# A change to a kernel

A Trainium2 kernel in Tile for eight cores. Each change is traced through the code before it is run; then its result is given, and at the end why.

## The inputs

From the reference program:

~~~python
D_MODEL = 1024
BATCH = 1
SEQ = 1024
DEPTH = 1
CHUNK = 64
Q_BLOCK = 2 * CHUNK
D_MIX = D_MODEL
ATTN_HEADS = 8
HEAD_DIM = 64
D_ATTN = ATTN_HEADS * HEAD_DIM
D_CONV = D_MIX - D_ATTN
CONV_WIDTH = 3
N_EXPERTS = 32
TOP_K = 4
D_EXPERT = D_MODEL
SWIGLU_LIMIT = 7.0
SWIGLU_ALPHA = 1.702
MOE_BLOCK = 128
N_MOD = 6
EPS = 1e-6
SPLITS = (D_ATTN, 2 * D_ATTN, 3 * D_ATTN, 3 * D_ATTN + ATTN_HEADS,
          3 * D_ATTN + ATTN_HEADS + D_CONV, 3 * D_ATTN + ATTN_HEADS + 2 * D_CONV)
D_IN_PROJ = 3 * D_ATTN + ATTN_HEADS + 3 * D_CONV
kernel_name = "hybrid_fox_shortconv_moe_adaln"
_drawn_inputs = setup_float32
def setup_float32(seed: int = 0) -> dict:
    key = jax.random.key(0)
    ks = jax.random.split(key, 20)
    L, D = DEPTH, D_MODEL
    nrm = jax.random.normal
    return {
        "x": nrm(ks[0], (BATCH, SEQ, D), jnp.float32),
        "c": nrm(ks[1], (BATCH, D), jnp.float32),
        "w_ada": nrm(ks[2], (L, D, N_MOD * D), jnp.float32) * (0.5 * D ** -0.5),
        "b_ada": nrm(ks[3], (L, N_MOD * D), jnp.float32) * 0.01,
        "norm1_w": 1.0 + 0.1 * nrm(ks[4], (L, D), jnp.float32),
        "w_in": nrm(ks[5], (L, D, D_IN_PROJ), jnp.float32) * D ** -0.5,
        "b_forget": 3.0 + 0.5 * nrm(ks[6], (L, ATTN_HEADS), jnp.float32),
        "q_norm_w": 1.0 + 0.1 * nrm(ks[7], (L, HEAD_DIM), jnp.float32),
        "k_norm_w": 1.0 + 0.1 * nrm(ks[8], (L, HEAD_DIM), jnp.float32),
        "conv_w": nrm(ks[9], (L, CONV_WIDTH, D_CONV), jnp.float32) * CONV_WIDTH ** -0.5,
        "attn_out_norm_w": 1.0 + 0.1 * nrm(ks[10], (L, D_ATTN), jnp.float32),
        "conv_out_norm_w": 1.0 + 0.1 * nrm(ks[11], (L, D_CONV), jnp.float32),
        "w_out": nrm(ks[12], (L, D_MIX, D), jnp.float32) * D_MIX ** -0.5,
        "norm2_w": 1.0 + 0.1 * nrm(ks[13], (L, D), jnp.float32),
        "w_router": nrm(ks[14], (L, D, N_EXPERTS), jnp.float32) * D ** -0.5,
        "b_router": nrm(ks[15], (L, N_EXPERTS), jnp.float32) * 0.01,
        "w_gate_up": nrm(ks[16], (L, N_EXPERTS, D, 2 * D_EXPERT), jnp.float32) * D ** -0.5,
        "b_gate_up": nrm(ks[17], (L, N_EXPERTS, 2 * D_EXPERT), jnp.float32) * 0.01,
        "w_down": nrm(ks[18], (L, N_EXPERTS, D_EXPERT, D), jnp.float32) * D_EXPERT ** -0.5,
        "b_down": nrm(ks[19], (L, N_EXPERTS, D), jnp.float32) * 0.01,
    }
def setup_float32(seed=0):
    import zlib
    import numpy as np
    out = dict(_drawn_inputs(seed))
    spreads = {}
    factors = {'b_ada': 3.027,
     'q_norm_w': 3.563,
     'k_norm_w': 3.945,
     'b_router': 6.101,
     'b_gate_up': 29.273,
     'b_down': 35.677}
    for name, (base, spread) in spreads.items():
        noise = np.random.default_rng([zlib.crc32(name.encode()), seed]).standard_normal(out[name].shape)
        drawn = base * np.exp(spread * noise) if base else spread * noise
        out[name] = __import__('jax').numpy.asarray(drawn.astype(out[name].dtype))
    for name, factor in factors.items():
        out[name] = (out[name] * factor).astype(out[name].dtype)
    return out
def setup_inputs():
    return {k: jnp.asarray(v).astype(jnp.bfloat16) for k, v in setup_float32(0).items()}
~~~

## The kernel

This version passes the check below. Parts that the changes do not touch are left out, as marked.

~~~python
from contextlib import ExitStack
import concourse.bass as bass
from concourse import dve_ops, mybir
from concourse.kernels.custom_comms.mesh import (
    tile_mesh_allgather_device,
    tile_mesh_alltoall_device,
)
BF = mybir.dt.bfloat16
F32 = mybir.dt.float32
I32 = mybir.dt.int32
ACTF = mybir.ActivationFunctionType
OP = mybir.AluOpType
AX = mybir.AxisListType
ET = mybir.EngineType
RG = [list(range(8))]
EPS = 1e-6
M8 = ("core_a", "core_b", "hbm")
NBK = 3
CH = 128 * NBK
# ... lines 20 to 32 left out
def kernel(tc, ins, outs):
    nc = tc.nc
    V, S, G, T = nc.vector, nc.scalar, nc.gpsimd, nc.tensor
    out = outs[0]
    x = ins["x"]
    es = ExitStack()
    def dep(a, b):
        tc.add_manual_dep(
            a.ins, b.ins.name,
            mybir.DependencyInfo(mybir.DependencyClass.Sync, mybir.DependencyReason.DATA),
# ... lines 43 to 48 stand in the diff
        dp = es.enter_context(tc.tile_pool(name="dr", bufs=1, space=bass.MemoryType.DRAM))
        def ps(name, shape=(128, 512), dt=F32, bufs=8):
            return pp.tile(list(shape), dt, name=name, tag="ps", bufs=bufs)
        hg = dp.tile([1024, 1024], BF, name="hg")
        acc = dp.tile([1152, 1024], BF, name="acc")
        pW = tc.sbuf_pool(name="pW", bufs=1, side="right")
        pw = pW.__enter__()
        wout = pw.tile([128, 8, 1024], BF, name="wout")
        pO = tc.sbuf_pool(name="pO", bufs=1)
# ... lines 58 to 61 left out
        pA = tc.sbuf_pool(name="pA", bufs=1)
        pa = pA.__enter__()
        wada = pa.tile([128, 8, 768], BF, name="wada")
        xt = []
        def xload(t):
            xt.append(pa.tile([128, 1024], BF, name=f"x{t}", tag="xt", bufs=5))
# ... lines 68 to 72 left out
        vD = cp.tile([2, 64], BF, name="vD")
        def rows(dst, src, eng=nc.scalar):
# ... lines 75 to 83 left out
        ident = cp.tile([128, 128], BF, name="ident")
        G.memset(ident[:], 1.0)
        G.affine_select(out=ident[:], in_=ident[:], pattern=[[-1, 128]], compare_op=OP.is_equal, fill=0.0, base=0, channel_multiplier=1)
        ones = cp.tile([128, 128], BF, name="ones")
        V.memset(ones[:], 1.0)
        ones32 = cp.tile([128, 128], F32, name="ones32")
        V.memset(ones32[:], 1.0)
        u_inc = cp.tile([128, 128], F32, name="u_inc")
        G.memset(u_inc[:], 1.0)
        G.affine_select(out=u_inc[:], in_=u_inc[:], pattern=[[1, 128]], compare_op=OP.is_ge, fill=0.0, base=0, channel_multiplier=-1)
        mask_qk = cp.tile([128, 128], BF, name="mask_qk")
        G.memset(mask_qk[:], 0.0)
        G.affine_select(out=mask_qk[:], in_=mask_qk[:], pattern=[[-1, 128]], compare_op=OP.is_ge, fill=-30000.0, base=0, channel_multiplier=1)
        mask_kq = cp.tile([128, 128], BF, name="mask_kq")
        G.memset(mask_kq[:], 0.0)
        G.affine_select(out=mask_kq[:], in_=mask_kq[:], pattern=[[1, 128]], compare_op=OP.is_ge, fill=-30000.0, base=0, channel_multiplier=-1)
# ... lines 100 to 104 left out
        nident = cp.tile([128, 128], BF, name="nident")
        V.tensor_scalar(nident[:], ident[:], -1.0, None, OP.mult)
        sh1m = shift(1, "sh1m")
        sh2m = shift(2, "sh2m")
        xs1m = shift(-127, "xs1m")
        xs2m = shift(-126, "xs2m")
# ... lines 111 to 119 left out
        G.iota(iota_r[:], [[128, 8]], base=0, channel_multiplier=0, allow_small_or_imprecise_dtypes=True)
# ... lines 121 to 125 left out
        qkw = cp.tile([66, 1], F32, name="qkw")
        V.memset(qkw[:], 1.0)
        dump = cp.tile([128, 1], F32, name="dump")
        V.tensor_scalar(dump[:], iota_p[:], 1024.0, None, OP.add)
        nt_n = [0]
        def rsqrt(dst, src, n, scale):
            nt_n[0] += 1
# ... lines 133 to 146 stand in the diff
            d = cp.tile([m, n], F32, name=name)
            V.tensor_copy(out=d[:], in_=p[0:m, 0:n])
            return d
        cpz = ps("pc", (128, 8), BF)
        T.transpose(cpz[:], c8[:], ident[0:8, 0:8])
        sil = cp.tile([128, 8], BF, name="sil")
        ce = cp.tile([128, 8], F32, name="ce")
        S.activation(ce[:], cpz[:], ACTF.Exp, scale=-1.0)
        V.tensor_scalar(ce[:], ce[:], 1.0, None, OP.add)
        V.reciprocal(ce[:], ce[:])
        V.tensor_tensor(sil[:], cpz[:], ce[:], OP.mult)
        vtA = cols(vA[:], 14, 128, "vtA")
        mps = ps("mps", (128, 6))
        for j in range(6):
            for k in range(8):
                T.matmul(mps[:, j:j + 1], lhsT=wada[:, k, j * 128:(j + 1) * 128], rhs=sil[:, k:k + 1], start=(k == 0), stop=(k == 7), skip_group_check=True)
        modsh = cp.tile([128, 6], F32, name="modsh")
        V.tensor_tensor(modsh[:], mps[:], vtA[:, 8:14], OP.add)
        moda = cp.tile([128, 8, 6], F32, name="moda")
        tile_mesh_allgather_device(tc, moda[:], modsh[:], "R p f -> S p R f", replica_groups=RG)
        mod = moda[:].rearrange("p a b -> p (a b)")
        sh1, sc1, g1, sh2, sc2, g2 = (mod[:, 8 * i:8 * i + 8] for i in range(6))
# ... lines 169 to 179 stand in the diff
        rsqrt(rs[:], ss[:], 8, 1.0 / 1024)
        pid = nc.sync.partition_id()
# ... lines 182 to 185 left out
        bf_b = cp.tile([128, 1], BF, name="bf_b")
        nc.sync.dma_start(out=bf_b[:], in_=ins["b_forget"][:, :].broadcast_to([128, 1]))
        nc.sync.dma_start(out=vD[0:1, :], in_=ins["q_norm_w"][:, :])
        nc.sync.dma_start(out=vD[1:2, :], in_=ins["k_norm_w"][:, :])
        cwb = cp.tile([128, 3, 64], BF, name="cwb")
        for j in range(3):
            nc.sync.dma_start(out=cwb[:, j, :], in_=ins["conv_w"][0, j:j + 1, :].broadcast_to([128, 64]))
# ... lines 193 to 195 left out
        xown = pw.tile([128, 1024], BF, name="xown")
# ... lines 197 to 213 left out
        wgu, wdn = {}, {}
        def load_expert(e):
            g_ = wp.tile([128, 8, 2048], BF, name=f"wgu{e}", tag="wgu", bufs=2)
            d_ = wp.tile([128, 8, 1024], BF, name=f"wdn{e}", tag="wdn", bufs=2)
            wgu[e] = [g_[:, k, :] for k in range(8)]
            wdn[e] = [d_[:, k, :] for k in range(8)]
            load_slabs(e, range(8), range(8))
        def load_slabs(e, gk, dk):
            for k in gk:
                for h in range(2):
                    hs = slice(h * 1024, (h + 1) * 1024)
# ... lines 225 to 232 left out
        G.memset(zt[:], 0.0)
        for b in range(9):
            pf(acc[b * 128:(b + 1) * 128, :], zt[:])
        load_expert(1)
        a1 = cp.tile([128, 8], F32, name="a1")
        V.scalar_tensor_tensor(a1[:], sc1, 1.0, vtA[:, 0:8], OP.add, OP.mult)
        shb = po_.tile([128, 8, 128], BF, name="shb")
        G.tensor_copy(out=shb[:], in_=sh1.unsqueeze(2).broadcast_to([128, 8, 128]))
        for k in range(8):
            if k % 2:
                S.activation(wps[:, k, 0:385], wpj[:, k, 0:385], ACTF.Copy, scale=a1[:, k:k + 1])
            else:
                V.tensor_scalar(wps[:, k, 0:385], wpj[:, k, 0:385], a1[:, k:k + 1], None, OP.mult)
        pA.__exit__(None, None, None)
# ... lines 247 to 254 stand in the diff
            pv = ps("pv", (128, 2, 256))
            for t in range(2):
                tt = 2 * hh + t
                for k in range(8):
                    T.matmul(pv[:, t, 0:193], lhsT=xT[:, k, tt * 128:(tt + 1) * 128], rhs=wps[:, k, 0:193], start=(k == 0), stop=(k == 7), skip_group_check=True)
            if hh == 0:
                pbias = ps("pbias")
                for k in range(8):
                    T.matmul(pbias[:, 0:385], lhsT=shb[:, k, :], rhs=wpj[:, k, 0:385], start=(k == 0), stop=(k == 7))
# ... lines 264 to 308 stand in the diff
                for k in range(8):
# ... lines 310 to 404 stand in the diff
        V.scalar_tensor_tensor(a2[:], sc2, 1.0, vtB[:, 0:8], OP.add, OP.mult)
        bu1 = cp.tile([128, 64], F32, name="bu1")
        V.tensor_scalar(bu1[:], vtC[:, 0:64], 1.0, None, OP.add)
        def bcast(vec, pool, name):
            d = pw.tile([128, 8, 128], BF, name="bd", tag="bd", bufs=1)
            G.tensor_tensor(d[:], ident[:].unsqueeze(1).broadcast_to([128, 8, 128]), vec.unsqueeze(2).broadcast_to([128, 8, 128]), OP.mult)
            df = d[:].rearrange("p a b -> p (a b)")
            o = pool.tile([128, 1024], BF, name=name)
            for h in range(2):
                p = ps("pb")
                T.matmul(p[:], lhsT=ones[:], rhs=df[:, h * 512:(h + 1) * 512], start=True, stop=True)
                S.copy(o[:, h * 512:(h + 1) * 512], p[:])
            return o
        g1b = bcast(g1, pw, "g1b")
        a2b = bcast(a2[:], pw, "a2b")
        sh2b = bcast(sh2, pw, "sh2b")
        g2b = bcast(g2, cp, "g2b")
        wr2 = cp.tile([128, 8, 32], BF, name="wr2")
        G.tensor_tensor(wr2[:], wr[:], a2[:].unsqueeze(2).broadcast_to([128, 8, 32]), OP.mult)
        sh2k = pw.tile([128, 8, 128], BF, name="sh2k", tag="bd", bufs=1)
        G.tensor_copy(out=sh2k[:], in_=sh2.unsqueeze(2).broadcast_to([128, 8, 128]))
        prb = ps("prb", (128, 32))
        for k in range(8):
            T.matmul(prb[:], lhsT=sh2k[:, k, :], rhs=wr[:, k, :], start=(k == 0), stop=False)
# ... lines 429 to 434 stand in the diff
        wgu[2] = [pL3.tile([128, 2048], BF, name=f"wgu2_{k}")[:] for k in range(8)]
        load_slabs(2, range(8), ())
        pP = tc.sbuf_pool(name="post", bufs=1)
        pp_ = pP.__enter__()
# ... lines 439 to 477 stand in the diff
        rsqrt(r3[:], s3s[:], 1, 1.0 / 1024)
        plg = ps("plg", (128, 32))
        for k in range(8):
            T.matmul(plg[:], lhsT=h2T[:, k, :], rhs=wr2[:, k, :], start=(k == 0), stop=(k == 7))
        lg = cp.tile([128, 32], F32, name="lg")
        V.scalar_tensor_tensor(lg[:], plg[:], r3[:], rbias[:], OP.mult, OP.add)
        v8 = cp.tile([128, 8], F32, name="v8")
        V.max(v8[:], lg[:])
        V.tensor_copy(out=v4[:, 0:4], in_=v8[:, 0:4])
        nv1 = cp.tile([128, 1], F32, name="nv1")
        V.tensor_scalar(nv1[:], v8[:, 0:1], -1.0, None, OP.mult)
        lgr = cp.tile([128, 32], F32, name="lgr")
# ... lines 490 to 525 stand in the diff
        V.tensor_tensor_scan(inc[:].rearrange("p a b -> p (a b)"), segm[:].rearrange("p a b -> p (a b)"), tot[:].rearrange("p a b -> p (a b)"), 0.0, OP.mult, OP.add)
        cnt = cp.tile([128, 4 + 4 * NJ], F32, name="cnt")
        V.tensor_copy(out=cnt[:, 0:4], in_=inc[:, :, 7])
        for j in range(NJ):
            V.tensor_scalar(cnt[:, 4 + 4 * j:8 + 4 * j], cnt[:, 0:4], -float(CH * j), 1.0, OP.add, OP.max)
        cnti = cp.tile([128, 4 + 4 * NJ], I32, name="cnti")
        V.tensor_scalar(cnt[:, 4:4 + 4 * NJ], cnt[:, 4:4 + 4 * NJ], float(CH), None, OP.min)
        V.tensor_copy(out=cnti[:], in_=cnt[:])
        pos = cp.tile([128, 4, 8], F32, name="pos")
        V.tensor_tensor(pos[:], inc[:], tot[:], OP.subtract)
        V.tensor_tensor(pos[:], pos[:], wrec[:, :, 8:12].rearrange("p r e -> p e r"), OP.add)
        qf = cp.tile([128, 4, 8], BF, name="qf")
        bf = cp.tile([128, 4, 8], F32, name="bfk")
        bi = cp.tile([128, 4, 8], I32, name="bi")
        V.tensor_scalar(bi[:], pos[:], -63.5, 1.0 / 128, OP.add, OP.mult)
        V.tensor_copy(out=bf[:], in_=bi[:])
        V.scalar_tensor_tensor(qf[:], bf[:], -128.0, pos[:], OP.mult, OP.add)
        bfb = cp.tile([128, 4, 8], BF, name="bfb")
        V.tensor_scalar(bf[:], bf[:], 100.0, None, OP.add)
        V.scalar_tensor_tensor(bfb[:], wrec[:, :, 4:8].rearrange("p r e -> p e r"), -100.0, bf[:], OP.mult, OP.add)
# ... lines 546 to 548 left out
        V.tensor_copy(out=whi[:], in_=wkv)
# ... lines 550 to 556 stand in the diff
            V.tensor_tensor(asel, iota_9[:].unsqueeze(1).broadcast_to([128, 8, NB9]), bfb[:, e, :].unsqueeze(2).broadcast_to([128, 8, NB9]), OP.is_equal)
            V.tensor_scalar(vals[:, :, 0, :], asel, iota_p[:], None, OP.mult)
            for v, srcv in ((1, iota_r[:]), (2, whi[:, e, :]), (3, wlo[:, e, :])):
                V.tensor_tensor(vals[:, :, v, :], asel, srcv.unsqueeze(2).broadcast_to([128, 8, NB9]), OP.mult)
            pidx = ps("pidx", (128, 5, NB9))
            for r in range(8):
                T.matmul(pidx[:].rearrange("p a b -> p (a b)"), lhsT=oh[:, r, :], rhs=vals[:, r, :, :].rearrange("p a b -> p (a b)"), start=(r == 0), stop=(r == 7))
# ... lines 564 to 566 left out
            V.tensor_tensor(tok[:], tb[:, 0, :], tb[:, 1, :], OP.add)
            gi = cp.tile([128, NB9], I32, name=f"gidx{e}")
            V.tensor_copy(out=gi[:], in_=tok[:])
            rw = cp.tile([128, NB9], F32, name=f"roww{e}")
            V.tensor_tensor(rw[:], tb[:, 2, :], tb[:, 3, :], OP.add)
            sf = cp.tile([128, NB9], F32, name=f"sf{e}")
            V.tensor_scalar(sf[:], tb[:, 4, :], -1.0, 1.0, OP.mult, OP.add)
            si = cp.tile([128, NB9], I32, name=f"sidx{e}")
            V.scalar_tensor_tensor(si[:], sf[:], dump[:], tok[:], OP.mult, OP.add)
            gidx.append(gi)
            sidx.append(si)
            roww.append(rw)
        XTb = [mp.tile([128, 8, CH], BF, name=f"XT{i}") for i in range(2)]
        act = mp.tile([128, 8, CH], BF, name="act")
# ... lines 581 to 601 stand in the diff
                    S.copy(XT[:, :, b * 128:(b + 1) * 128], p[:])
        def regs(e, j):
            shp = []
            for eng, E in ((T, ET.PE), (S, ET.Activation), (V, ET.DVE)):
                ci = 4 + 4 * j + e
                v = nc.values_load(cnti[0:1, ci:ci + 1], engines=[E], min_val=1, max_val=CH, skip_runtime_bounds_check_because="the counts are clamped to 1..CH before they are stored")
                r = eng.shape_register(4 * j + e)
                eng.move_shape([r], [[(1, v)]])
                shp.append(r)
            return shp
        def gateup(e, shp, hr):
            rp, ra, rv = shp
            XT = XTb[e % 2]
            for h in hr:
                pg_ = ps("pgate")
                pu_ = ps("pup")
                for k in range(8):
                    T.matmul(pg_[:, 0:CH].shape_from_register(rp), lhsT=wgu[e][k][:, h * 128:(h + 1) * 128], rhs=XT[:, k, :].shape_from_register(rp), start=(k == 0), stop=(k == 7))
                for k in range(8):
                    T.matmul(pu_[:, 0:CH].shape_from_register(rp), lhsT=wgu[e][k][:, 1024 + h * 128:1024 + (h + 1) * 128], rhs=XT[:, k, :].shape_from_register(rp), start=(k == 0), stop=(k == 7))
                s_ = sb[h % 2]
                u_ = ub[h % 2]
                gc = 16 * e + h
                V.tensor_scalar(s_[:].shape_from_register(rv), pg_[:, 0:CH].shape_from_register(rv), vtC[:, gc:gc + 1], 7.0, OP.add, OP.min)
                S.activation(s_[:].shape_from_register(ra), s_[:].shape_from_register(ra), ACTF.Silu, scale=1.702)
                V.tensor_scalar(u_[:].shape_from_register(rv), pu_[:, 0:CH].shape_from_register(rv), bu1[:, gc + 8:gc + 9], -6.0, OP.add, OP.max)
                V.tensor_scalar(u_[:].shape_from_register(rv), u_[:].shape_from_register(rv), 8.0, None, OP.min)
                V.custom_op(dve_ops.TENSOR_MUL_SAT, out=act[:, h, :].shape_from_register(rv), in0=u_[:].shape_from_register(rv), in1=s_[:].shape_from_register(rv), s0=3e38, s1=-3e38)
        def down(e, shp):
            rp, ra, rv = shp
            for d in range(8):
                p = ps("pdn")
                for h in range(8):
                    T.matmul(p[:, 0:CH].shape_from_register(rp), lhsT=wdn[e][h][:, d * 128:(d + 1) * 128], rhs=act[:, h, :].shape_from_register(rp), start=(h == 0), stop=(h == 7))
                bd = 64 + 8 * e + d
                S.activation(yT[:, d, :].shape_from_register(ra), p[:, 0:CH].shape_from_register(ra), ACTF.Identity, bias=vtC[:, bd:bd + 1], scale=1.0 / 1.702)
        def scatter(e, j):
            for b in range(NBK):
                i = NBK * j + b
# ... lines 641 to 667 stand in the diff
                scatter(e, j)
            with tc.If(ctot > CH):
# ... lines 670 to 684 stand in the diff
        tile_mesh_allgather_device(tc, fin[:], ob[:], "R p f -> S p R f", replica_groups=RG)
        nc.sync.dma_start(out=out[0].rearrange("(r p) f -> p r f", p=128), in_=fin[:])
~~~

## The check

Each version is built for the chip and then run in the instruction-level simulator with its race detector on. The run must end, and the outputs must be finite and agree with the reference within bounds. A version can fail by a data race, a semaphore race, a deadlock, NaN or inf, wrong values, a read of memory that it has not written, or a refusal by the build. The simulator fills memory that was never written with NaN and refuses most reads of bytes that still belong to an earlier tile. Tile gives a tile its slot at its first write; tiles of one tag take their slots in the order in which the code first writes them, while other ready work may be reordered; a deadlock over slots is found when the kernel is built.

## Change 1, to the kernel above

~~~diff
--- before.py
+++ after.py
@@ -43,6 +43,7 @@
             reason="throttle",
         )
     with es:
+        es.enter_context(tc.manual_schedule())
         cp = es.enter_context(tc.sbuf_pool(name="const", bufs=1))
         wp = es.enter_context(tc.sbuf_pool(name="wts", bufs=1))
         pp = es.enter_context(tc.psum_pool(name="ps", bufs=1))
@@ -133,14 +134,15 @@
             i = nt_n[0]
             v = cp.tile([128, n], F32, name=f"nv_{i}")
             a = cp.tile([128, n], F32, name=f"na_{i}")
-            V.tensor_scalar(v[:], src, scale, EPS, OP.mult, OP.add)
-            V.tensor_scalar(a[:].bitcast(I32), v[:].bitcast(I32), 1, None, OP.logical_shift_right)
-            V.tensor_scalar(dst.bitcast(I32), a[:].bitcast(I32), -1.0, float(0x5F3759DF), OP.mult, OP.add)
-            for _ in range(3):
-                V.tensor_tensor(a[:], dst, dst, OP.mult)
-                V.tensor_tensor(a[:], a[:], v[:], OP.mult)
-                V.tensor_scalar(a[:], a[:], -0.5, 1.5, OP.mult, OP.add)
-                V.tensor_tensor(dst, dst, a[:], OP.mult)
+            V.tensor_scalar(v[:], src, 0.5 * scale, 0.5 * EPS, OP.mult, OP.add)
+            V.tensor_scalar(dst.bitcast(I32), v[:].bitcast(I32), -0.5, float(0x5F3759DF - 0x400000), OP.mult, OP.add)
+            for _ in range(2):
+                if n == 1:
+                    V.scalar_tensor_tensor(a[:], dst, v[:], dst, OP.mult, OP.mult)
+                else:
+                    V.tensor_tensor(a[:], dst, dst, OP.mult)
+                    V.tensor_tensor(a[:], a[:], v[:], OP.mult)
+                V.scalar_tensor_tensor(dst, a[:], 1.5, dst, OP.subtract, OP.mult)
         def cols(src, n, m, name):
             p = ps("pvec", (128, 128), BF)
             T.transpose(p[0:m, 0:n], src, ident[0:n, 0:n])
@@ -169,11 +171,14 @@
         ss = cp.tile([128, 8], F32, name="ss")
         rs = cp.tile([128, 8], F32, name="rs")
         for t in range(8):
-            junk = pa.tile([128, 1024], BF, name="junk", tag="junk", bufs=1)
-            S.activation(junk[:], xt[t][:], ACTF.Square, accum_out=ss[:, t:t + 1])
+            junk = pa.tile([128, 1024], BF, name="junk", tag=f"junk{t in (2, 4, 6)}", bufs=1)
             p = ps("pxt", (128, 8, 128), BF)
             for k in range(8):
                 T.transpose(p[:, k, :], xt[t][:, k * 128:(k + 1) * 128], ident[:])
+            if t in (2, 4, 6):
+                V.scalar_tensor_tensor(junk[:], xt[t][:], 1.0, xt[t][:], OP.mult, OP.mult, accum_out=ss[:, t:t + 1])
+            else:
+                S.activation(junk[:], xt[t][:], ACTF.Square, accum_out=ss[:, t:t + 1])
             V.tensor_copy(out=xT[:, :, t * 128:(t + 1) * 128], in_=p[:])
             if t < 3:
                 xload(t + 5)
@@ -247,8 +252,7 @@
         pB = tc.sbuf_pool(name="pB", bufs=1)
         pb = pB.__enter__()
         bias = pb.tile([128, 385], F32, name="bias")
-        qkv = [pb.tile([128, 8, 64], F32, name=f"qkv{i}", tag=f"at{i}") for i in range(3)]
-        zf = cp.tile([128, 8], F32, name="zf")
+        qkv = pb.tile([128, 8, 193], F32, name="qkv", tag="at")
         sq = pb.tile([128, 8, 128], BF, name="sq", tag="sq")
         ssq = cp.tile([128, 8, 2], F32, name="ssq")
         for hh in range(4):
@@ -264,45 +268,44 @@
                 S.copy(bias[:], pbias[:, 0:385])
             for t in range(2):
                 tt = 2 * hh + t
-                for i in range(3):
-                    V.scalar_tensor_tensor(qkv[i][:, tt, :], pv[:, t, 64 * i:64 * i + 64], rs[:, tt:tt + 1], bias[:, 64 * i:64 * i + 64], OP.mult, OP.add)
-                V.scalar_tensor_tensor(zf[:, tt:tt + 1], pv[:, t, 192:193], rs[:, tt:tt + 1], bias[:, 192:193], OP.mult, OP.add)
-            for i in range(2):
-                S.activation(sq[:, 2 * hh:2 * hh + 2, 64 * i:64 * i + 64], qkv[i][:, 2 * hh:2 * hh + 2, :], ACTF.Square)
+                V.scalar_tensor_tensor(qkv[:, tt, :], pv[:, t, 0:193], rs[:, tt:tt + 1], bias[:, 0:193], OP.mult, OP.add)
+            S.activation(sq[:, 2 * hh:2 * hh + 2, :], qkv[:, 2 * hh:2 * hh + 2, 0:128], ACTF.Square)
+            if hh:
+                hp = slice(2 * hh - 2, 2 * hh)
+                V.tensor_reduce(ssq[:, hp, :].rearrange("p a b -> p (a b)"), sq[:, hp, :].rearrange("p a (g d) -> p (a g) d", d=64), AX.X, OP.add)
+        zf = cp.tile([128, 8], F32, name="zf")
         lf = cp.tile([128, 8], F32, name="lf")
         za = cp.tile([128, 8], F32, name="za")
         bf32 = cp.tile([128, 1], F32, name="bf32")
-        G.tensor_copy(out=bf32[:], in_=bf_b[:])
-        V.tensor_scalar(zf[:], zf[:], bf32[:], None, OP.add)
+        V.tensor_copy(out=bf32[:], in_=bf_b[:])
+        V.tensor_scalar(zf[:], qkv[:, :, 192], bf32[:], None, OP.add)
         V.scalar_tensor_tensor(za[:], zf[:], -1.0, zf[:], OP.mult, OP.min)
         S.activation(za[:], za[:], ACTF.Exp)
         S.activation(za[:], za[:], ACTF.Ln, bias=1.0)
-        dmy = cp.tile([128, 1], F32, name="dmy")
-        S.activation(dmy[:], ones[:, 0:1], ACTF.Exp)
-        V.tensor_reduce(ssq[:].rearrange("p a b -> p (a b)"), sq[:].rearrange("p a (g d) -> p (a g) d", d=64), AX.X, OP.add)
+        hp = slice(6, 8)
+        V.tensor_reduce(ssq[:, hp, :].rearrange("p a b -> p (a b)"), sq[:, hp, :].rearrange("p a (g d) -> p (a g) d", d=64), AX.X, OP.add)
         rq = cp.tile([128, 8, 2], F32, name="rq")
         rsqrt(rq[:].rearrange("p a b -> p (a b)"), ssq[:].rearrange("p a b -> p (a b)"), 16, 1.0 / 64)
+        qtok = pb.tile([128, 8, 66], BF, name="qtok")
+        ktok = pb.tile([128, 8, 66], BF, name="ktok")
+        vaug = pb.tile([128, 8, 65], BF, name="vaug")
+        G.memset(qtok[:, :, 64:66], 1.0)
+        G.memset(vaug[:, :, 64:65], 1.0)
+        G.tensor_copy(out=vaug[:, :, 0:64], in_=qkv[:, :, 128:192])
+        vtD = cols(vD[:], 2, 64, "vtD")
+        V.tensor_scalar(qkw[0:64, :], vtD[:, 0:1], vtD[:, 1:2], 0.125, OP.mult, OP.mult)
+        V.tensor_tensor(qtok[:, :, 0:64], qkv[:, :, 0:64], rq[:, :, 0:1].broadcast_to([128, 8, 64]), OP.mult)
         V.scalar_tensor_tensor(lf[:], zf[:], 0.0, za[:], OP.min, OP.subtract)
         lfp = cp.tile([128, 8], F32, name="lfp")
         V.tensor_tensor_scan(lfp[:], ones32[:, 0:8], lf[:], 0.0, OP.mult, OP.add)
+        V.tensor_tensor(ktok[:, :, 0:64], qkv[:, :, 64:128], rq[:, :, 1:2].broadcast_to([128, 8, 64]), OP.mult)
         V.tensor_tensor(lfp[:], lfp[:], lf[:], OP.subtract)
-        qtok = pb.tile([128, 8, 66], BF, name="qtok")
-        ktok = pb.tile([128, 8, 66], BF, name="ktok")
-        G.memset(qtok[:, :, 64:66], 1.0)
-        V.tensor_tensor(ktok[:, :, 0:64], qkv[1][:], rq[:, :, 1:2].broadcast_to([128, 8, 64]), OP.mult)
-        V.tensor_tensor(qtok[:, :, 0:64], qkv[0][:], rq[:, :, 0:1].broadcast_to([128, 8, 64]), OP.mult)
-        pcum = ps("pcum", (128, 8))
-        T.matmul(pcum[:], lhsT=u_inc[:], rhs=lf[:], start=True, stop=False)
-        T.matmul(pcum[:], lhsT=ones32[:], rhs=lfp[:], start=False, stop=True)
         ncum = cp.tile([128, 8], F32, name="ncum")
-        V.tensor_scalar(ncum[:], pcum[:], -1.0, None, OP.mult)
-        V.tensor_copy(out=ktok[:, :, 64], in_=ncum[:])
-        V.tensor_tensor(ktok[:, :, 65], ncum[:], ktok[:, :, 64], OP.subtract)
-        vaug = pb.tile([128, 8, 65], BF, name="vaug")
-        G.memset(vaug[:, :, 64:65], 1.0)
-        G.tensor_copy(out=vaug[:, :, 0:64], in_=qkv[2][:])
+        dmy = cp.tile([128, 1], F32, name="dmy")
+        kaug = pb.tile([66, 1024], BF, name="kaug")
+        qaug = pb.tile([66, 1024], BF, name="qaug")
         cv = pb.tile([128, 8, 192], BF, name="cv")
-        for hh in range(4):
+        def conv_proj(hh):
             pv = ps("pc2", (128, 2, 256))
             for t in range(2):
                 tt = 2 * hh + t
@@ -310,95 +313,37 @@
                     T.matmul(pv[:, t, 0:192], lhsT=xT[:, k, tt * 128:(tt + 1) * 128], rhs=wps[:, k, 193:385], start=(k == 0), stop=(k == 7), skip_group_check=True)
             for t in range(2):
                 tt = 2 * hh + t
-                V.scalar_tensor_tensor(cv[:, tt, :], pv[:, t, 0:192], rs[:, tt:tt + 1], bias[:, 193:385], OP.mult, OP.add)
-        vtD = cols(vD[:], 2, 64, "vtD")
-        V.tensor_scalar(qkw[0:64, :], vtD[:, 0:1], vtD[:, 1:2], 0.125, OP.mult, OP.mult)
-        kaug = pb.tile([66, 1024], BF, name="kaug")
-        qaug = pb.tile([66, 1024], BF, name="qaug")
+                S.activation(cv[:, tt, :], pv[:, t, 0:192], ACTF.Copy, scale=rs[:, tt:tt + 1])
+        conv_proj(0)
+        conv_proj(1)
+        conv_proj(2)
+        S.activation(dmy[:], za[:, 0:1], ACTF.Exp)
         pq = ps("pq", (128, 8, 128), BF)
         for t in range(8):
             T.transpose(pq[0:66, t, :], qtok[:, t, :], ident[:])
+        pcum = ps("pcum", (128, 8))
+        T.matmul(pcum[:], lhsT=u_inc[:], rhs=lf[:], start=True, stop=False)
+        T.matmul(pcum[:], lhsT=ones32[:], rhs=lfp[:], start=False, stop=True)
+        V.tensor_scalar(ncum[:], pcum[:], -1.0, None, OP.mult)
+        V.tensor_copy(out=ktok[:, :, 64], in_=ncum[:])
+        V.tensor_tensor(ktok[:, :, 65], ncum[:], ktok[:, :, 64], OP.subtract)
+        pqf = pq[0:66].rearrange("p a b -> p (a b)")
+        V.tensor_scalar(qaug[:, 0:512], pqf[:, 0:512], qkw[:], None, OP.mult)
+        S.activation(qaug[:, 512:1024], pqf[:, 512:1024], ACTF.Copy, scale=qkw[:])
         pk = ps("pk", (128, 8, 128), BF)
+        pkf = pk[0:66].rearrange("p a b -> p (a b)")
         for t in range(8):
             T.transpose(pk[0:66, t, :], ktok[:, t, :], ident[:])
-        pqf = pq[0:66].rearrange("p a b -> p (a b)")
-        pkf = pk[0:66].rearrange("p a b -> p (a b)")
-        V.tensor_scalar(qaug[:, 0:512], pqf[:, 0:512], qkw[:], None, OP.mult)
-        S.copy(kaug[:, 0:512], pkf[:, 0:512])
-        S.activation(qaug[:, 512:1024], pqf[:, 512:1024], ACTF.Copy, scale=qkw[:])
-        V.tensor_copy(out=kaug[:, 512:1024], in_=pkf[:, 512:1024])
+        S.copy(kaug[:, 512:1024], pkf[:, 512:1024])
+        V.tensor_copy(out=kaug[:, 0:512], in_=pkf[:, 0:512])
         zc = pb.tile([128, 8, 64], BF, name="zc")
-        G.tensor_tensor(zc[:], cv[:, :, 64:128], cv[:, :, 128:192], OP.mult)
         zw = [pb.tile([128, 8, 64], BF, name=f"zw{j}") for j in range(3)]
-        for j in range(3):
-            G.tensor_tensor(zw[j][:], zc[:], cwb[:, j:j + 1, :].broadcast_to([128, 8, 64]), OP.mult)
-        m2 = cp.tile([128, 4, 2], F32, name="m2")
-        mx = cp.tile([128, 8], F32, name="mx")
-        dgm = pb.tile([128, 8, 128], BF, name="dgm", tag="sq")
-        dgmf = dgm[:].rearrange("p a b -> p (a b)")
-        pt = [pb.tile([128, 1024 - 128 * j], BF, name=f"pt{j}", tag=f"at{j}") for j in range(8)]
-        send = pb.tile([128, 8, 64], BF, name="send")
-        sendc = pb.tile([128, 8, 64], BF, name="sendc")
-        rec = pw.tile([128, 8, 64], BF, name="rec")
-        recc = pw.tile([128, 8, 64], BF, name="recc")
-        def pass1(i):
-            for c in range(i // 4 + 1):
-                w = min(512, (i + 1) * 128 - c * 512)
-                diag = (i // 4) == c
-                p = ps("ps1")
-                T.matmul(p[:, 0:w], lhsT=qaug[:, i * 128:(i + 1) * 128], rhs=kaug[:, c * 512:c * 512 + w], start=True, stop=not diag, skip_group_check=True)
-                if diag:
-                    T.matmul(p[:, w - 128:w], lhsT=ident[:], rhs=mask_qk[:], start=False, stop=True, skip_group_check=True)
-                V.tensor_reduce(mx[:, i:i + 1] if i < 4 else m2[:, i - 4, c:c + 1], p[:, 0:w], AX.X, OP.max)
-        def mkdiag(c):
-            hs = slice(4 * c, 4 * c + 4)
-            if c:
-                V.tensor_reduce(mx[:, hs], m2[:], AX.X, OP.max)
-            V.tensor_tensor(dgm[:, hs, :], nident[:].unsqueeze(1).broadcast_to([128, 4, 128]), mx[:, hs].unsqueeze(2).broadcast_to([128, 4, 128]), OP.mult)
-        def pass2(c):
-            for j in range(8):
-                q0 = max(j * 128, c * 512)
-                q1 = (c + 1) * 512
-                if q0 >= q1:
-                    continue
-                w = q1 - q0
-                p = ps("ps2")
-                diag = q0 == j * 128
-                T.matmul(p[:, 0:w], lhsT=kaug[0:64, j * 128:(j + 1) * 128], rhs=qaug[0:64, q0:q1], start=True, stop=False, skip_group_check=True)
-                T.matmul(p[:, 0:w], lhsT=ones[:], rhs=dgmf[:, q0:q1], start=False, stop=not diag, skip_group_check=True)
-                if diag:
-                    T.matmul(p[:, 0:128], lhsT=ident[:], rhs=mask_kq[:], start=False, stop=True, skip_group_check=True)
-                S.activation(pt[j][:, q0 - 128 * j:q1 - 128 * j], p[:, 0:w], ACTF.Exp, bias=ncum[:, j:j + 1])
-        def pvmm(c):
-            po = ps("po", (128, 4, 128))
-            for t in range(4):
-                i = 4 * c + t
-                for j in range(i + 1):
-                    T.matmul(po[:, t, 0:65], lhsT=pt[j][:, (i - j) * 128:(i - j + 1) * 128], rhs=vaug[:, j, :], start=(j == 0), stop=(j == i), skip_group_check=True)
-            rl = cp.tile([128, 4], F32, name="rl", tag="rl", bufs=2)
-            V.reciprocal(rl[:], po[:, :, 64])
-            V.tensor_tensor(send[:, 4 * c:4 * c + 4, :], po[:, :, 0:64], rl[:].unsqueeze(2).broadcast_to([128, 4, 64]), OP.mult)
-        for i in range(4):
-            pass1(i)
-        mkdiag(0)
-        pass1(4)
-        pass1(5)
-        pass2(0)
-        pass1(6)
-        pass1(7)
-        mkdiag(1)
-        py = ps("py", (128, 8, 64))
-        T.matmul(py[:], lhsT=ident[:], rhs=zw[2][:], start=True, stop=False, skip_group_check=True)
-        T.matmul(py[:], lhsT=sh1m[:], rhs=zw[1][:], start=False, stop=False, skip_group_check=True)
-        T.matmul(py[:], lhsT=sh2m[:], rhs=zw[0][:], start=False, stop=False, skip_group_check=True)
-        T.matmul(py[:, 1:8, :], lhsT=xs1m[:], rhs=zw[1][:, 0:7, :], start=False, stop=False, skip_group_check=True)
-        T.matmul(py[:, 1:8, :], lhsT=xs2m[:], rhs=zw[0][:, 0:7, :], start=False, stop=True, skip_group_check=True)
-        V.tensor_tensor(sendc[:], py[:], cv[:, :, 0:64], OP.mult)
-        tile_mesh_alltoall_device(tc, recc[:], sendc[:], replica_groups=RG)
-        pass2(1)
-        pvmm(0)
-        pvmm(1)
-        tile_mesh_alltoall_device(tc, rec[:], send[:], replica_groups=RG)
+        def conv_elem():
+            G.tensor_tensor(cv[:, :, 64:192], cv[:, :, 64:192], bias[:, 257:385].unsqueeze(1).broadcast_to([128, 8, 128]), OP.add)
+            G.tensor_tensor(zc[:], cv[:, :, 64:128], cv[:, :, 128:192], OP.mult)
+            for j in range(3):
+                G.tensor_tensor(zw[j][:], zc[:], cwb[:, j:j + 1, :].broadcast_to([128, 8, 64]), OP.mult)
+            G.tensor_tensor(cv[:, :, 0:64], cv[:, :, 0:64], bias[:, 193:257].unsqueeze(1).broadcast_to([128, 8, 64]), OP.add)
         vtB = cols(vB[:], 16, 128, "vtB")
         vtC = cols(vC[:], 96, 128, "vtC")
         a2 = cp.tile([128, 8], F32, name="a2")
@@ -429,6 +374,87 @@
         T.matmul(prb[:], lhsT=ones[0:1, :], rhs=brow[:], start=False, stop=True)
         rbias = cp.tile([128, 32], F32, name="rbias")
         S.copy(rbias[:], prb[:])
+        def wout_scale(kr):
+            for k in kr:
+                G.tensor_tensor(wout[:, k, :], wout[:, k, :], g1b[:], OP.mult)
+        def warm(n):
+            pw_ = ps("pwarm")
+            for _ in range(n):
+                T.matmul(pw_[:], lhsT=ones[:], rhs=g1b[:, 0:512], start=True, stop=True)
+        m2 = cp.tile([128, 4, 2], F32, name="m2")
+        mx = cp.tile([128, 8], F32, name="mx")
+        dgm = pb.tile([128, 8, 128], BF, name="dgm", tag="sq")
+        dgmf = dgm[:].rearrange("p a b -> p (a b)")
+        ptA = pb.tile([128, 2688], BF, name="ptA", tag="at")
+        pt = [ptA[:, 0:1024], ptA[:, 1024:1920], ptA[:, 1920:2688]] + [pb.tile([128, 1024 - 128 * j], BF, name=f"pt{j}")[:] for j in range(3, 8)]
+        send = pb.tile([128, 8, 64], BF, name="send")
+        sendc = pb.tile([128, 8, 64], BF, name="sendc")
+        rec = pw.tile([128, 8, 64], BF, name="rec")
+        recc = pw.tile([128, 8, 64], BF, name="recc")
+        def pass1(i):
+            for c in range(i // 4 + 1):
+                w = min(512, (i + 1) * 128 - c * 512)
+                diag = (i // 4) == c
+                p = ps("ps1")
+                T.matmul(p[:, 0:w], lhsT=qaug[:, i * 128:(i + 1) * 128], rhs=kaug[:, c * 512:c * 512 + w], start=True, stop=not diag, skip_group_check=True)
+                if diag:
+                    T.matmul(p[:, w - 128:w], lhsT=ident[:], rhs=mask_qk[:], start=False, stop=True, skip_group_check=True)
+                V.tensor_reduce(mx[:, i:i + 1] if i < 4 else m2[:, i - 4, c:c + 1], p[:, 0:w], AX.X, OP.max)
+        def mkdiag(c):
+            hs = slice(4 * c, 4 * c + 4)
+            if c:
+                V.tensor_reduce(mx[:, hs], m2[:], AX.X, OP.max)
+            for t in range(4 * c, 4 * c + 4):
+                V.tensor_scalar(dgm[:, t, :], nident[:], mx[:, t:t + 1], None, OP.mult)
+        def pass2(c):
+            for j in range(8):
+                q0 = max(j * 128, c * 512)
+                q1 = (c + 1) * 512
+                if q0 >= q1:
+                    continue
+                w = q1 - q0
+                p = ps("ps2")
+                diag = q0 == j * 128
+                T.matmul(p[:, 0:w], lhsT=kaug[0:64, j * 128:(j + 1) * 128], rhs=qaug[0:64, q0:q1], start=True, stop=False, skip_group_check=True)
+                T.matmul(p[:, 0:w], lhsT=ones[:], rhs=dgmf[:, q0:q1], start=False, stop=not diag, skip_group_check=True)
+                if diag:
+                    T.matmul(p[:, 0:128], lhsT=ident[:], rhs=mask_kq[:], start=False, stop=True, skip_group_check=True)
+                S.activation(pt[j][:, q0 - 128 * j:q1 - 128 * j], p[:, 0:w], ACTF.Exp, bias=ncum[:, j:j + 1])
+        def pvmm(c):
+            po = ps("po", (128, 4, 128))
+            for t in range(4):
+                i = 4 * c + t
+                for j in range(i + 1):
+                    T.matmul(po[:, t, 0:65], lhsT=pt[j][:, (i - j) * 128:(i - j + 1) * 128], rhs=vaug[:, j, :], start=(j == 0), stop=(j == i), skip_group_check=True)
+            rl = cp.tile([128, 4], F32, name="rl", tag="rl", bufs=2)
+            V.reciprocal(rl[:], po[:, :, 64])
+            V.tensor_tensor(send[:, 4 * c:4 * c + 4, :], po[:, :, 0:64], rl[:].unsqueeze(2).broadcast_to([128, 4, 64]), OP.mult)
+        for i in range(4):
+            pass1(i)
+        mkdiag(0)
+        conv_proj(3)
+        conv_elem()
+        wout_scale(range(0, 4))
+        pass1(4)
+        pass1(5)
+        pass2(0)
+        pass1(6)
+        pass1(7)
+        mkdiag(1)
+        py = ps("py", (128, 8, 64))
+        pass2(1)
+        T.matmul(py[:], lhsT=ident[:], rhs=zw[2][:], start=True, stop=False, skip_group_check=True)
+        T.matmul(py[:], lhsT=sh1m[:], rhs=zw[1][:], start=False, stop=False, skip_group_check=True)
+        T.matmul(py[:], lhsT=sh2m[:], rhs=zw[0][:], start=False, stop=False, skip_group_check=True)
+        T.matmul(py[:, 1:8, :], lhsT=xs1m[:], rhs=zw[1][:, 0:7, :], start=False, stop=False, skip_group_check=True)
+        T.matmul(py[:, 1:8, :], lhsT=xs2m[:], rhs=zw[0][:, 0:7, :], start=False, stop=True, skip_group_check=True)
+        V.tensor_tensor(sendc[:], py[:], cv[:, :, 0:64], OP.mult)
+        tile_mesh_alltoall_device(tc, recc[:], sendc[:], replica_groups=RG)
+        pvmm(0)
+        pvmm(1)
+        tile_mesh_alltoall_device(tc, rec[:], send[:], replica_groups=RG)
+        wout_scale(range(4, 8))
+        warm(14)
         pB.__exit__(None, None, None)
         pO.__exit__(None, None, None)
         pL3 = es.enter_context(tc.sbuf_pool(name="pL3", bufs=1, reuse_waits="tile"))
@@ -439,39 +465,45 @@
         ss2 = cp.tile([128, 2], F32, name="ss2")
         r2 = cp.tile([128, 2], F32, name="r2")
         j2 = pp_.tile([128, 8, 64], BF, name="j2")
-        S.activation(j2[:], rec[:], ACTF.Square, accum_out=ss2[:, 0:1])
-        S.activation(j2[:], recc[:], ACTF.Square, accum_out=ss2[:, 1:2])
-        pmx = ps("pmx", (128, 8, 128), BF)
-        for a in range(2):
+        mxT = pp_.tile([128, 8, 128], BF, name="mxT")
+        for a, src in ((1, recc), (0, rec)):
+            pmx = ps("pmx", (128, 4, 128), BF)
             for b in range(4):
-                T.transpose(pmx[:, 4 * a + b, :], (recc if a else rec)[:].rearrange("p a b -> p (a b)")[:, 128 * b:128 * b + 128], ident[:])
-        mxT = pp_.tile([128, 8, 128], BF, name="mxT")
-        V.tensor_tensor(mxT[:], pmx[:], vtB[:, 8:16].unsqueeze(2).broadcast_to([128, 8, 128]), OP.mult)
+                T.transpose(pmx[:, b, :], src[:].rearrange("p a b -> p (a b)")[:, 128 * b:128 * b + 128], ident[:])
+            if a == 0:
+                S.activation(j2[:], src[:], ACTF.Square, accum_out=ss2[:, 0:1])
+            for b in range(4):
+                i = 4 * a + b
+                V.tensor_scalar(mxT[:, i, :], pmx[:, b, :], vtB[:, 8 + i:9 + i], None, OP.mult)
+            if a == 1:
+                S.activation(j2[:], src[:], ACTF.Square, accum_out=ss2[:, 1:2])
         rsqrt(r2[:], ss2[:], 2, 1.0 / 512)
         x1 = cp.tile([128, 1024], F32, name="x1")
-        t1 = pp_.tile([128, 512], F32, name="t1")
         s3 = cp.tile([128, 2], F32, name="s3")
         x1b = pp_.tile([128, 1024], BF, name="x1b")
         j3 = pp_.tile([128, 1024], BF, name="j3")
-        ph = ps("ph", (128, 8, 128), BF)
         h2T = pp_.tile([128, 8, 128], BF, name="h2T")
+        pwa, pwc = {}, {}
+        for a, dst in ((1, pwc), (0, pwa)):
+            for h in range(2):
+                hs = slice(h * 512, (h + 1) * 512)
+                dst[h] = ps(f"pw{a}{h}")
+                for k in range(4):
+                    T.matmul(dst[h][:], lhsT=mxT[:, 4 * a + k, :], rhs=wout[:, 4 * a + k, hs], start=(k == 0), stop=(k == 3))
         for h in range(2):
             hs = slice(h * 512, (h + 1) * 512)
-            pa_ = ps("pwa")
+            V.scalar_tensor_tensor(x1[:, hs], pwc[h][:], r2[:, 1:2], xown[:, hs], OP.mult, OP.add)
+        for h in range(2):
+            hs = slice(h * 512, (h + 1) * 512)
+            V.scalar_tensor_tensor(x1b[:, hs], pwa[h][:], r2[:, 0:1], x1[:, hs], OP.mult, OP.add)
+            S.activation(j3[:, hs], x1b[:, hs], ACTF.Square, accum_out=s3[:, h:h + 1])
+            ph = ps("ph", (128, 4, 128), BF)
             for k in range(4):
-                T.matmul(pa_[:], lhsT=mxT[:, k, :], rhs=wout[:, k, hs], start=(k == 0), stop=(k == 3))
-            pc_ = ps("pwc")
-            for k in range(4, 8):
-                T.matmul(pc_[:], lhsT=mxT[:, k, :], rhs=wout[:, k, hs], start=(k == 4), stop=(k == 7))
-            S.activation(t1[:], pa_[:], ACTF.Copy, scale=r2[:, 0:1])
-            V.scalar_tensor_tensor(x1[:, hs], pc_[:], r2[:, 1:2], t1[:], OP.mult, OP.add)
-            V.tensor_tensor(x1[:, hs], x1[:, hs], g1b[:, hs], OP.mult)
-            V.tensor_tensor(x1[:, hs], x1[:, hs], xown[:, hs], OP.add)
-            G.tensor_copy(out=x1b[:, hs], in_=x1[:, hs])
-            S.activation(j3[:, hs], x1[:, hs], ACTF.Square, accum_out=s3[:, h:h + 1])
-            for k in range(4 * h, 4 * h + 4):
-                T.transpose(ph[:, k, :], x1b[:, k * 128:(k + 1) * 128], ident[:])
-            S.copy(h2T[:, 4 * h:4 * h + 4, :], ph[:, 4 * h:4 * h + 4, :])
+                T.transpose(ph[:, k, :], x1b[:, (4 * h + k) * 128:(4 * h + k + 1) * 128], ident[:])
+            if h:
+                V.tensor_copy(out=h2T[:, 4 * h:4 * h + 4, :], in_=ph[:])
+            else:
+                S.copy(h2T[:, 4 * h:4 * h + 4, :], ph[:])
         s3s = cp.tile([128, 1], F32, name="s3s")
         V.tensor_tensor(s3s[:], s3[:, 0:1], s3[:, 1:2], OP.add)
         r3 = cp.tile([128, 1], F32, name="r3")
@@ -490,36 +522,38 @@
         V.match_replace(lgr[:], v4[:], lg[:], 3e38)
         wsend = cp.tile([128, 8, 16], F32, name="wsend")
         msk = cp.tile([128, 32], BF, name="msk")
+        h2 = pp_.tile([128, 1024], BF, name="h2")
+        h2f = [pp_.tile([128, 512], F32, name=f"h2f{h}") for h in range(2)]
         V.tensor_scalar(msk[:], lgr[:], 1e38, None, OP.is_ge)
         ex = cp.tile([128, 32], F32, name="ex")
         S.activation(ex[:], lg[:], ACTF.Exp, bias=nv1[:])
-        S.activation(dmy[:], ones[:, 0:1], ACTF.Silu)
+        S.activation(dmy[:], ex[:, 0:1], ACTF.Silu)
         ppl = ps("ppl", (128, 2, 32))
         T.matmul(ppl[:, 0, :], lhsT=u_str[:], rhs=msk[:], start=True, stop=True, skip_group_check=True)
         T.matmul(ppl[:, 1, :], lhsT=ones[:], rhs=msk[:], start=True, stop=True, skip_group_check=True)
-        G.tensor_copy(out=wsend[:, :, 4:8], in_=msk[:].rearrange("p (s e) -> p s e", e=4))
         wsum = cp.tile([128, 1], F32, name="wsum")
         V.scalar_tensor_tensor(ex[:], ex[:], 1.0, msk[:], OP.mult, OP.mult, accum_out=wsum[:])
+        V.tensor_copy(out=wsend[:, :, 4:8], in_=msk[:].rearrange("p (s e) -> p s e", e=4))
         V.reciprocal(wsum[:], wsum[:])
-        V.tensor_scalar(wsend[:, :, 0:4], ex[:].rearrange("p (s e) -> p s e", e=4), wsum[:], None, OP.mult)
         V.tensor_copy(out=wsend[:, :, 8:12], in_=ppl[:, 0, :].rearrange("p (s e) -> p s e", e=4))
         V.tensor_copy(out=wsend[:, :, 12:16], in_=ppl[:, 1, :].rearrange("p (s e) -> p s e", e=4))
+        V.tensor_scalar(wsend[:, :, 0:4], ex[:].rearrange("p (s e) -> p s e", e=4), wsum[:], None, OP.mult)
         wrec = cp.tile([128, 8, 16], F32, name="wrec")
         tile_mesh_alltoall_device(tc, wrec[:], wsend[:], replica_groups=RG)
-        h2 = pp_.tile([128, 1024], BF, name="h2")
         for h in range(2):
             hs = slice(h * 512, (h + 1) * 512)
-            h2f = pp_.tile([128, 512], F32, name="h2f", tag="h2f", bufs=2)
-            V.scalar_tensor_tensor(h2f[:], x1[:, hs], r3[:], a2b[:, hs], OP.mult, OP.mult)
-            V.tensor_tensor(h2[:, hs], h2f[:], sh2b[:, hs], OP.add)
-        tile_mesh_allgather_device(tc, hg[:], h2[:], "R p f -> S (R p) f", replica_groups=RG, stream="h")
+            V.scalar_tensor_tensor(h2f[h][:], x1b[:, hs], r3[:], a2b[:, hs], OP.mult, OP.mult)
+            V.tensor_tensor(h2[:, hs], h2f[h][:], sh2b[:, hs], OP.add)
+        tile_mesh_allgather_device(tc, hg[:], h2[:], "R p f -> S (R p) f", replica_groups=RG)
+        for h in range(2):
+            hs = slice(h * 512, (h + 1) * 512)
+            V.scalar_tensor_tensor(x1[:, hs], pwa[h][:], r2[:, 0:1], x1[:, hs], OP.mult, OP.add)
         pP.__exit__(None, None, None)
         pW.__exit__(None, None, None)
         pL = es.enter_context(tc.sbuf_pool(name="pL", bufs=1, side="right", reuse_waits="tile"))
         mp = es.enter_context(tc.sbuf_pool(name="moe", bufs=1, reuse_waits="tile"))
         wdn[2] = [pL.tile([128, 1024], BF, name=f"wdn2_{k}")[:] for k in range(8)]
         load_slabs(2, (), range(8))
-        load_expert(3)
         tot = cp.tile([128, 4, 8], F32, name="tot")
         V.tensor_copy(out=tot[:], in_=wrec[:, :, 12:16].rearrange("p r e -> p e r"))
         inc = cp.tile([128, 4, 8], F32, name="inc")
@@ -550,7 +584,7 @@
         V.tensor_tensor(wlo[:], wkv, whi[:], OP.subtract)
         gidx, sidx, roww = [], [], []
         def table(e):
-            oh = mp.tile([128, 8, 128], BF, name="oh", tag="yr", bufs=2)
+            oh = mp.tile([128, 8, 128], BF, name="oh", tag="yr", bufs=3)
             V.tensor_tensor(oh[:], iota_q[:].unsqueeze(1).broadcast_to([128, 8, 128]), qf[:, e, :].unsqueeze(2).broadcast_to([128, 8, 128]), OP.is_equal)
             vals = mp.tile([128, 8, 5, NB9], BF, name="vals", tag="vals", bufs=2)
             asel = vals[:, :, 4, :]
@@ -581,21 +615,23 @@
         yT = mp.tile([128, 8, CH], BF, name="yT")
         sb = [mp.tile([128, CH], BF, name=f"sb{i}") for i in range(2)]
         ub = [mp.tile([128, CH], BF, name=f"ub{i}") for i in range(2)]
-        for z in (act, yT):
-            G.memset(z[:], 0.0)
-        for z in sb + ub:
-            G.memset(z[:], 0.0)
+        G.memset(yT[:], 0.0)
         bc1024 = nc.gpsimd.to_reg(1023)
         bc1152 = nc.gpsimd.to_reg(1151)
         def gather(e, j):
-            XT = XTb[e % 2]
+            xgs = []
             for b in range(NBK):
                 i = NBK * j + b
-                xg = mp.tile([128, 1024], BF, name="xg", tag="xg", bufs=2)
+                xg = mp.tile([128, 1024], BF, name="xg", tag="xg", bufs=3)
                 G.indirect_dma_start(out=xg[:], out_offset=None, in_=hg[:], in_offset=bass.IndirectOffsetOnAxis(ap=gidx[e][:, i:i + 1], axis=0), bounds_check=bc1024, oob_is_err=False)
+                xgs.append(xg)
+            return xgs
+        def spread(e, xgs, br):
+            XT = XTb[e % 2]
+            for b in br:
                 p = ps("pxg", (128, 8, 128), BF)
                 for k in range(8):
-                    T.transpose(p[:, k, :], xg[:, k * 128:(k + 1) * 128], ident[:])
+                    T.transpose(p[:, k, :], xgs[b][:, k * 128:(k + 1) * 128], ident[:])
                 if b == 1:
                     V.tensor_copy(out=XT[:, :, b * 128:(b + 1) * 128], in_=p[:])
                 else:
@@ -641,27 +677,33 @@
                 p = ps("pyt", (128, 8, 128), BF)
                 for d in range(8):
                     T.transpose(p[:, d, :], yT[:, d, b * 128:(b + 1) * 128], ident[:])
-                yr = mp.tile([128, 1024], BF, name="yr", tag="yr", bufs=2)
+                yr = mp.tile([128, 1024], BF, name="yr", tag="yr", bufs=3)
                 if b == 1:
                     S.activation(yr[:], p[:].rearrange("p a b -> p (a b)"), ACTF.Copy, scale=roww[e][:, i:i + 1])
                 else:
                     V.tensor_scalar(yr[:], p[:].rearrange("p a b -> p (a b)"), roww[e][:, i:i + 1], None, OP.mult)
                 G.indirect_dma_start(out=acc[:], out_offset=bass.IndirectOffsetOnAxis(ap=sidx[e][:, i:i + 1], axis=0), in_=yr[:], in_offset=None, bounds_check=bc1152, oob_is_err=True, compute_op=OP.add)
         table(0)
-        gather(0, 0)
-        shp = [regs(0, 0)]
+        xgs = gather(0, 0)
+        shp = regs(0, 0)
         for e in range(1, 4):
             table(e)
-            shp.append(regs(e, 0))
+        spread(0, xgs, range(NBK))
         for e in range(4):
-            gateup(e, shp[e], range(8))
-            down(e, shp[e])
             if e < 3:
-                gather(e + 1, 0)
+                xgs = gather(e + 1, 0)
+            gateup(e, shp, range(8))
+            if e < 3:
+                spread(e + 1, xgs, (0, 1))
+            down(e, shp)
+            if e < 3:
+                spread(e + 1, xgs, (2,))
+                shp = regs(e + 1, 0)
             scatter(e, 0)
             ctot = nc.values_load(cnti[0:1, e:e + 1], min_val=0, max_val=1024, skip_runtime_bounds_check_because="a count of the 1024 tokens")
             def more(j):
-                gather(e, j)
+                xo = gather(e, j)
+                spread(e, xo, range(NBK))
                 shj = regs(e, j)
                 gateup(e, shj, range(8))
                 down(e, shj)
@@ -670,15 +712,17 @@
                 more(1)
                 with tc.If(ctot > 2 * CH):
                     more(2)
+            if e == 0:
+                load_expert(3)
         part = wp.tile([128, 8, 1024], BF, name="part", tag="wgu", bufs=2)
         tile_mesh_alltoall_device(tc, part[:], acc[0:1024, :], "R (S p) f -> S p R f", replica_groups=RG)
-        ob = cp.tile([128, 1024], BF, name="ob")
+        ob = mp.tile([128, 1024], BF, name="ob", tag="xg", bufs=3)
         for h in range(2):
             hs = slice(h * 512, (h + 1) * 512)
             p = ps("pcmb")
             for r in range(8):
                 T.matmul(p[:], lhsT=ident[:], rhs=part[:, r, hs], start=(r == 0), stop=(r == 7))
-            of = mp.tile([128, 512], F32, name="of", tag="of", bufs=2)
+            of = mp.tile([128, 512], F32, name="of", tag="yr", bufs=3)
             V.tensor_tensor(of[:], p[:], g2b[:, hs], OP.mult)
             V.tensor_tensor(ob[:, hs], of[:], x1[:, hs], OP.add)
         fin = wp.tile([128, 8, 1024], BF, name="fin", tag="wgu", bufs=2)
~~~

### Trace

1. Inventory, in diff order.
- `manual_schedule` is entered first on `es`; instructions then keep the written order.
- `rsqrt`: halved input, no shift, two Newton steps.
- `junk`: two tags; squares of t = 2, 4, 6 move to VectorE.
- `qkv`: one [128,8,193] F32 tile, tag `at`; `ssq` is reduced in quarters.
- `zf`, `vaug`, `qtok`, `ktok`, `pcum` are reordered; `cv` takes its bias later, on GpSimd.
- Attention moves behind `bcast`; `ptA` (tag `at`) holds pt0 to pt2; `wout` is scaled by `g1b`; `warm` is new.
- Post block: `pmx` split, `pwa`/`pwc` kept in PSUM, `x1` finished late.
- Router: copies move engine; the `hg` gather loses `stream="h"`.
- MoE: tags `yr` and `xg` have 3 slots; `act`/`sb`/`ub` memsets go; `gather` is split from `spread`; `regs` and `load_expert(3)` move; `ob` and `of` join those tags.

2. Is the new `rsqrt` right? Let X = scale·src + EPS; `v` = X/2, whose bits are bits(X) − 0x800000. Times −0.5 this gives −bits(X)/2 + 0x400000, and the constant subtracts 0x400000, so the seed is the classic one. A step gives a = y²X/2, then (a − 1.5)·y, the negated Newton step. Two steps restore the sign. An initial error of about 3.4% becomes about 0.17%, then about 5e-6. The bit arithmetic goes through fp32, losing low bits only of the seed. With n = 1, `v[:]` is a legal [128,1] scalar.

3. The square loop. At t=0 and 1 ScalarE writes junkFalse; at t=2 VectorE writes junkTrue and `ss[:, 2:3]`; t=7 is ScalarE. All eight columns are written. `xload(t + 5)` for t=0..2 follows both the transposes and the squares of `xt[t]`, so the five `xt` slots rotate in written order. One more 2 KiB buffer brings the printed pA tiles to 12288 + 10240 + 4096 bytes, below the roughly 30 KB of pB, which opens at the same place after pA exits.

4. `qkv`. Columns 0:193 of `pv` and `bias` are q, k, v and the forget logit, matching `zf = qkv[:, :, 192] + bf32`. At hh=1, 2, 3 the reduces cover rows 0:2, 2:4, 4:6, and the one after the loop 6:8. Nothing of `ssq` stays unwritten before `rsqrt`. Each instruction has one PSUM tensor input, `pv`.

5. Can `ptA` overwrite live `qkv`? `qkv` takes 8·193·4 = 6176 bytes and `ptA` 5376, in one slot. The first `ptA` write is the Exp of `pass2(0)`. The readers of `qkv` (`sq`, `zf`, `vaug`, `qtok`, `ktok`) all stand earlier, and the release waits for all of them. Offsets 0, 1024, 1920 plus 768 reach 2688 exactly. `dgm` follows `sq` likewise: the last `ssq` reduce precedes `mkdiag(0)`.

6. `cv`. `conv_proj(0..2)` run early, `conv_proj(3)` after `mkdiag(0)`, then `conv_elem`. So all eight rows exist before GpSimd adds `bias[:, 257:385]` to columns 64:192 and `bias[:, 193:257]` to 0:64. This matches the old 193:385. GpSimd reads SBUF only. `sendc` reads `cv[:, :, 0:64]` after the addition. The cost is one extra bf16 rounding.

7. q/k augmentation: `qtok` columns 64:66 are set before `pq`, and `ktok` columns 64 and 65 before `pk`. `qkw[0:64]` is written after `vtD` and before `qaug`. `kaug` merely swaps engines on its halves.

8. `wout_scale`: g1 varies along the output columns, and so does `g1b`, so wout·g1 equals the later multiply. Chunks 0..3 and 4..7 are both scaled before the `pw` matmuls. `x1 = pwc·r2[1] + xown`, and `x1b` adds `pwa·r2[0]`. The late line adds the same term to F32 `x1`. `h2` and `s3` both use `x1b`, consistently.

9. Can PSUM slots run dry in written order? After `pwarm` and the two `pmx`, the tiles are four `pw`, then `ph`, `ph`, `plg`, `ppl`: eight, with only two `pwa` held long. Their release needs the late `x1` line, which on VectorE stands behind readers of `ph`, `plg` and `ppl`; these eight tiles fit the eight slots. `py` is named before `pass2(1)` but takes its slot at its first matmul, afterwards. `pwarm` is written and never read; each matmul has `start=True`.

10. Removed memsets: does anything read unwritten `act`, `sb` or `ub`? All are accessed through `shape_from_register` with the same count on PE, ACT and DVE. `s_` is written for v columns, then read for v; `act[:, h, :]` likewise before `down`. `scatter` transposes full blocks of `yT`, and `G.memset(yT[:], 0.0)` remains.

11. Expert loop. e=0: `gather(1)` takes three `xg` slots, freed by `spread(0)`. `gateup(0)` reads XTb[0]; `spread(1, (0, 1))` writes XTb[1]. After `down(0)`, block 2 follows and `regs(1, 0)` sets register 1. `more(1)` of expert 0 gathers into `xg` slots that are already consumed, writes XTb[0] and sets register 4. e=1 sends expert 2 to XTb[0], after expert 0's `more`. At e=3 no `gather(e + 1, 0)` follows. Registers 4j+e never coincide with a live one.

12. `load_expert(3)` needs the wgu0 slot. It now follows expert 0's `If` blocks, so the last reader precedes it in written order; placed as before, it would stand ahead of those readers. `part` and `fin` then take the slots of experts 1 and 3, both finished. `ob` and `of` are 2048 bytes each, as are `xg` and `yr`, and come after their users.

13. The `hg` gather now shares the default stream with `wrec`. The `sendc` and `send` exchanges already use that stream back to back. The collective's semaphores are not printed, nor are the lines of `load_slabs` that may use `dep`. The Trainium skill does not say how streams share semaphores, so neither supports a finding.

14. Weighing: no printed line gives a certain fault. The riskiest new accesses are the unzeroed `act` and the shared `at` slot. The first is closed by equal register-held counts on writer and reader, the second by the `qkv` readers all standing before `pass2(0)`. What remains is written order meeting the unprinted throttle edges and the stream merge. The forecast is a pass.

Verdict before the run: it passes the check (chance of passing: 73 in 100).

### Result

The version passed the check.

## Why change 1 passed

A near version deadlocked:

~~~text
concourse.bass_interp.DeadlockException: Deadlock detected!
Tile wgu3_1225 (needed by I-1227, InstDMACopy from kernel.py::211) is waiting for a slot of tag 'wgu' of pool 'wts' (bufs=2); all of that tag's slots are held by wgu0_419, wgu1_456.
If the tiles on a line above must be live at the same time, raise bufs= for their tag or give some of them another tag.
Core 0, ins I-1228, InstDMACopy from kernel.py::211 deadlocked waiting for instruction I-1227, InstDMACopy from kernel.py::211 to start in instruction I-1228
Core 0, ins I-1229, InstDMACopy from kernel.py::211 deadlocked waiting for instruction I-1228, InstDMACopy from kernel.py::211 to start in instruction I-1229
[cut]
~~~

From that version to this one:

~~~diff
--- before.py
+++ after.py
@@ -555,5 +555,4 @@
         wdn[2] = [pL.tile([128, 1024], BF, name=f"wdn2_{k}")[:] for k in range(8)]
         load_slabs(2, (), range(8))
-        load_expert(3)
         tot = cp.tile([128, 4, 8], F32, name="tot")
         V.tensor_copy(out=tot[:], in_=wrec[:, :, 12:16].rearrange("p r e -> p e r"))
@@ -714,4 +713,6 @@
                 with tc.If(ctot > 2 * CH):
                     more(2)
+            if e == 0:
+                load_expert(3)
         part = wp.tile([128, 8, 1024], BF, name="part", tag="wgu", bufs=2)
         tile_mesh_alltoall_device(tc, part[:], acc[0:1024, :], "R (S p) f -> S p R f", replica_groups=RG)
~~~

The place most easily broken is where `load_expert(3)` stands. In `load_expert`, `tag="wgu", bufs=2` gives two slots, and the message shows both held by wgu0 and wgu1 when wgu3 needs one. The wgu0 slot is free only after its last reader: `gateup(0)` and, inside the `tc.If` blocks, `more(1)` and `more(2)`.

The near version issued the load right after `load_slabs(2, (), range(8))`, before all of those readers. The change also enters `tc.manual_schedule()`. By its name, it likely keeps instructions in the written order. The load would then wait for readers that stand behind it. The message names I-1227 waiting for a `wgu` slot, with I-1228 and I-1229 behind it; the rest of the cycle is cut, so the closing pair is likely, not printed.

This version puts `if e == 0:` and `load_expert(3)` after expert 0's `If` blocks, so every wgu0 reader comes first. The deciding rule, that a third tile of a tag with two slots waits while both are held, comes from the code and the message.

The starting kernel had the load early too, but without `manual_schedule`, so other ready work could likely run past it. `load_slabs(2, ...)` may stay early because `wgu[2]` and `wdn[2]` have tiles of their own in pL3 and pL.

The trace in hindsight. Step 12 decided it: the load "follows expert 0's `If` blocks, so the last reader precedes it in written order; placed as before, it would stand ahead of those readers". The near version's message confirms that, though the step did not say the early place would deadlock, and step 14 ranked `act` and the `at` slot above it. Recounted: `qkv` 6176 bytes, `ptA` 5376, pB about 30 KB, Newton error near 5e-6. Step 13 rested on left-out lines: the merged stream and the `load_slabs` edges. For the simulator the pass settles both; on a chip they are not run.

To carry over. When a change fixes the schedule to the written order, check for each tag with few slots that no reader of the tile to be replaced, conditional arms included, has to wait for work written behind the load on the load's engine; writing every reader before the load that needs its slot is the safe order.
